# A change to a kernel

A Trainium2 kernel in Tile for eight cores. Each change is traced through the code before it is run; then its result is given, and at the end why.

## The inputs

From the reference program:

~~~python
D_MODEL = 1024
BATCH = 1
SEQ = 512
DEPTH = 1
DEC_BATCH = 1
DEC_SEQ = 1024
PAST_LEN = 128
HEAD_DIM = 64
N_HEADS = D_MODEL // HEAD_DIM
A_HEADS = N_HEADS // 2
A_KV_HEADS = 2
A_GROUP = A_HEADS // A_KV_HEADS
A_RADIUS = 128
B_HEADS = N_HEADS - A_HEADS
B_DILATIONS = ((128, 1), (512, 4), (2048, 16))
A_WIDTH = A_HEADS * HEAD_DIM
A_KV_WIDTH = A_KV_HEADS * HEAD_DIM
B_WIDTH = B_HEADS * HEAD_DIM
MIX_WIDTH = A_WIDTH + B_WIDTH
IN_WIDTH = A_WIDTH + 2 * A_KV_WIDTH + 3 * B_WIDTH
N_EXPERTS = 16
N_GROUPS = 4
EXPERTS_PER_GROUP = N_EXPERTS // N_GROUPS
TOP_K = 2
D_EXPERT = 256
D_SHARED = 256
DEEPNORM_ALPHA = (2 * DEPTH) ** 0.25
DEEPNORM_BETA = (8 * DEPTH) ** -0.25
LN_EPS = 1e-5
RMS_EPS = 1e-6
kernel_name = "hybrid_bidir_window_dilated_moe_encoder"
_drawn_inputs = setup_float32
def setup_float32(seed: int = 0) -> dict:
    key = jax.random.key(0)
    ks = jax.random.split(key, 22)
    nrm = jax.random.normal
    f32 = jnp.float32
    col_scale = jnp.concatenate([
        jnp.ones((A_WIDTH + A_KV_WIDTH,), f32),
        jnp.full((A_KV_WIDTH,), DEEPNORM_BETA, f32),
        jnp.ones((2 * B_WIDTH,), f32),
        jnp.full((B_WIDTH,), DEEPNORM_BETA, f32)])
    return {
        "x_prompt": nrm(ks[0], (BATCH, SEQ, D_MODEL), f32),
        "x_sample": nrm(ks[1], (DEC_BATCH, DEC_SEQ, D_MODEL), f32),
        "w_in": nrm(ks[2], (DEPTH, D_MODEL, IN_WIDTH), f32) * D_MODEL ** -0.5 * col_scale,
        "sink_a": nrm(ks[3], (DEPTH, A_HEADS), f32),
        "norm_a": 1.0 + 0.02 * nrm(ks[4], (DEPTH, A_WIDTH), f32),
        "norm_b": 1.0 + 0.02 * nrm(ks[5], (DEPTH, B_WIDTH), f32),
        "w_out": nrm(ks[6], (DEPTH, MIX_WIDTH, D_MODEL), f32) * MIX_WIDTH ** -0.5 * DEEPNORM_BETA,
        "ln1_g": 1.0 + 0.02 * nrm(ks[7], (DEPTH, D_MODEL), f32),
        "ln1_b": 0.02 * nrm(ks[8], (DEPTH, D_MODEL), f32),
        "w_router": nrm(ks[9], (D_MODEL, N_EXPERTS), f32) * D_MODEL ** -0.5,
        "router_bias": 0.01 * nrm(ks[10], (N_EXPERTS,), f32),
        "w_gate": nrm(ks[11], (DEPTH, N_EXPERTS, D_MODEL, D_EXPERT), f32) * D_MODEL ** -0.5,
        "w_up": nrm(ks[12], (DEPTH, N_EXPERTS, D_MODEL, D_EXPERT), f32) * D_MODEL ** -0.5,
        "w_down": nrm(ks[13], (DEPTH, N_EXPERTS, D_EXPERT, D_MODEL), f32) * D_EXPERT ** -0.5 * DEEPNORM_BETA,
        "ws_gate": nrm(ks[14], (DEPTH, D_MODEL, D_SHARED), f32) * D_MODEL ** -0.5,
        "ws_up": nrm(ks[15], (DEPTH, D_MODEL, D_SHARED), f32) * D_MODEL ** -0.5,
        "ws_down": nrm(ks[16], (DEPTH, D_SHARED, D_MODEL), f32) * D_SHARED ** -0.5 * DEEPNORM_BETA,
        "ln2_g": 1.0 + 0.02 * nrm(ks[17], (DEPTH, D_MODEL), f32),
        "ln2_b": 0.02 * nrm(ks[18], (DEPTH, D_MODEL), f32),
    }
def setup_float32(seed=0):
    import zlib
    import numpy as np
    out = dict(_drawn_inputs(seed))
    spreads = {}
    factors = {}
    for name, (base, spread) in spreads.items():
        noise = np.random.default_rng([zlib.crc32(name.encode()), seed]).standard_normal(out[name].shape)
        drawn = base * np.exp(spread * noise) if base else spread * noise
        out[name] = __import__('jax').numpy.asarray(drawn.astype(out[name].dtype))
    for name, factor in factors.items():
        out[name] = (out[name] * factor).astype(out[name].dtype)
    return out
def setup_inputs():
    return {k: jnp.asarray(v).astype(jnp.bfloat16) for k, v in setup_float32(0).items()}
~~~

## The kernel

This version passes the check below. Parts that the changes do not touch are left out, as marked.

~~~python
import contextlib
import ml_dtypes
import numpy as np
import concourse.bass as bass
from concourse import mybir
from concourse.replica_groups import get_cc_xor_peer_info
BF = mybir.dt.bfloat16
F32 = mybir.dt.float32
OP = mybir.AluOpType
AF = mybir.ActivationFunctionType
AX = mybir.AxisListType
ALL = ("core_a", "core_b", "hbm")
CAP = 48
ALPHA = 2.0 ** 0.25
GROUPS = [list(range(8))]
STREAM = {False: {}, True: {"stream": "slow"}}
TOK = ((0, 128), (1, 64))
# ... lines 18 to 70 left out
def kernel(tc, ins, outs):
    nc = tc.nc
    pid = nc.partition_id()
    V, A, P, T = nc.vector, nc.scalar, nc.gpsimd, nc.tensor
# ... lines 75 to 79 left out
    def attention_true_max(cp, mixT, qT, kv, vk, V1, sink, ident):
        with tc.psum_pool(name="tmp", bufs=2) as pp, tc.sbuf_pool(name="tms", bufs=2, side="right") as sb:
# ... lines 82 to 87 left out
            for hd in range(2):
                part = slice(64 * hd, 64 * hd + 64)
                keys = kv if hd == 0 else vk
                vals = slice(0, 64) if hd == 0 else slice(128, 192)
                bias = sb.tile([128, 1920], F32, name="bias", bufs=1)
                nc.sync.dma_start(out=bias[:], in_=ds_d[1 + hd])
                V.scalar_tensor_tensor(out=bias[:], in0=dist[:], scalar=slope[:, hd:hd + 1], in1=bias[:], op0=OP.mult, op1=OP.add)
                for seq in range(2):
                    base, L = 512 * seq, 512 * (seq + 1)
                    for qb in range(L // 128):
                        sm = sb.tile([128, 1024], F32, name="sm")
                        for c in range(0, L, 512):
                            ps = pp.tile([128, 512], F32, name="ps")
# ... lines 101 to 125 left out
    def body(slow, bad):
        A.preload_act_table_set("natural_log_exp_and_others")
        with tc.sbuf_pool(name="const", bufs=1) as cp:
# ... lines 129 to 136 left out
            xoT = cp.tile([128, 8, 192], BF, name="xoT")
# ... lines 138 to 156 left out
            g1T = cp.tile([128, 2, 8], BF, name="g1T")
# ... lines 158 to 165 left out
            ident = cb[:, 0:128]
            bd = cb[:, 128:256]
            ut = cb[:, 256:384]
# ... lines 169 to 172 left out
            ndiag = cf[:, 16:32].rearrange("p (i j) -> p i j", i=4)
# ... lines 174 to 184 left out
            lnp = cp.tile([128, 4, 1024], BF, name="lnp")
            for i, nm in enumerate(["ln1_g", "ln1_b", "ln2_g", "ln2_b"]):
                held.append(lambda i=i, nm=nm: nc.sync.dma_start(out=lnp[:, i, :], in_=ins[nm][0, :].partition_broadcast(128)))
            lnq = cp.tile([128, 4, 512], BF, name="lnq")
# ... lines 189 to 191 left out
            wsg = cp.tile([128, 8, 256], BF, name="wsg")
            wsu = cp.tile([128, 8, 256], BF, name="wsu")
            wsd = cp.tile([128, 2, 1024], BF, name="wsd")
            held.append(lambda: nc.sync.dma_start(out=wsg[:], in_=ins["ws_gate"][0].rearrange("(t p) f -> p t f", p=128)))
            held.append(lambda: nc.sync.dma_start(out=wsu[:], in_=ins["ws_up"][0].rearrange("(t p) f -> p t f", p=128)))
            held.append(lambda: nc.sync.dma_start(out=wsd[:], in_=ins["ws_down"][0].rearrange("(t p) f -> p t f", p=128)))
            wg = cp.tile([128, 2, 8, 256], BF, name="wg")
            wu = cp.tile([128, 2, 8, 256], BF, name="wu")
            wd = cp.tile([128, 2, 2, 1024], BF, name="wd")
            nrmf = cp.tile([128, 8], F32, name="nrmf")
            P.tensor_scalar(out=nrmf[:], in0=nrm[:], scalar1=1.0 / ALPHA, scalar2=None, op0=OP.mult)
# ... lines 203 to 210 stand in the diff
            V.memset(lzero[:], 0.0)
            lsink = cp.tile([128, 128], BF, name="lsink")
            V.memset(lsink[:], 0.0)
            V.tensor_copy(out=lsink[0:1, 64:128], in_=esink[0:1, :].to_broadcast([1, 64]))
            V.tensor_tensor(out=lsink[32:33, 64:128], in0=esink[32:33, :].to_broadcast([1, 64]), in1=lsink[0:1, 64:128], op=OP.subtract)
# ... lines 216 to 224 stand in the diff
            wl = cp.tile([128, 2, 16], BF, name="wl")
            wlr = cp.tile([128, 8, 32], BF, name="wlr")
            wlr2 = cp.tile([128, 8, 32], BF, name="wlr2")
            def a2a(dst, src, pat, kind="rearrange"):
                with tc.collective(replica_groups=GROUPS, shared_outs=[dst], sems=1, **STREAM[slow]) as cc:
                    (recv,) = cc.sems
                    inc = cc.remote_dma_broadcast_einops(dst, src, remote_sem=recv, **{kind: pat})
                    cc.wait_inc(recv, inc, acquire=[dst])
            def a2a_pieces(steps, dst, pat):
                with tc.collective(replica_groups=GROUPS, shared_outs=dst, sems=len(steps), **STREAM[slow]) as cc:
                    sent = []
                    for recv, step in zip(cc.sems, steps):
                        to, src = step()
                        sent.append((recv, cc.remote_dma_broadcast_einops(to, src, remote_sem=recv, rearrange=pat), to))
                    for recv, inc, to in sent:
                        cc.wait_inc(recv, inc, acquire=[to])
            def gather(cc, recv, dst, src, stores):
                for arm in tc.SwitchCoreId([mybir.EngineType.Pool, mybir.EngineType.SP], n=256):
                    rank = arm.logical % 8
                    if rank == 0:
                        cc.wait_entry_barrier(synchronizes=[dst])
                        total = 0
                        for r in range(1, 8):
                            total += bin(get_cc_xor_peer_info(arm.logical + r, r, node_id_4=arm.node_id_4).peer_dma_mask).count("1")
                        cc.wait_inc(recv, total, acquire=[dst])
                        for o, x in stores:
                            nc.sync.dma_start(out=o, in_=x)
                    else:
                        to = get_cc_xor_peer_info(arm.logical, rank, node_id_4=arm.node_id_4)
                        cc.remote_dma(dst[:, rank - 1:rank], src, remote_sem=recv, pid=to.peer_pid,
                                      routing_id=to.peer_routing_id, dma_engine_mask=to.peer_dma_mask)
            def transposes(dst, full, packed, ti):
                if ti == 0:
                    for t in range(8):
                        T.transpose(dst[:, t], full[:, t * 128:t * 128 + 128], ident)
                    return [(slice(4 * k, 4 * k + 4), dst[:, 4 * k:4 * k + 4]) for k in range(2)]
                for t in range(4):
                    T.transpose(dst[:, 2 * t:2 * t + 2].rearrange("p a n -> p (a n)"), packed[:, t * 128:t * 128 + 128], ident)
                return [(slice(4 * k, 4 * k + 4), dst[:].rearrange("p (t k) n -> p k t n", k=2)[:, k]) for k in range(2)]
            last_pv = []
            def keep_warm(pool, n, tag, after):
                w = pool.tile([128, 512], F32, name="warm", tag=tag)
                with tc.issue_after(after.ins):
                    for _ in range(n):
                        T.matmul(w[:], lzero[:], ones[:], start=True, stop=True)
            def hold(dma, ins):
                tc.add_manual_dep(dma.ins, ins.ins.name, mybir.DependencyInfo(mybir.DependencyClass.Sync, mybir.DependencyReason.DATA), reason="after the exchange")
# ... lines 272 to 288 left out
            with tc.psum_pool(name="pj", bufs=2) as pj, tc.psum_pool(name="sp", bufs=3) as sp, \
# ... lines 290 to 295 left out
                for g in range(2):
                    ps = pj.tile([128, 192], F32, name="kvp", tag="pj")
# ... lines 298 to 305 left out
                def project(ch):
                    c = slice(ch * 512, ch * 512 + 512)
                    for g, dst in ((0, qT), (1, vk)):
                        ps = pj.tile([128, 512], F32, name="proj", tag="pj")
# ... lines 310 to 351 left out
                def head_b(seq):
# ... lines 353 to 378 left out
                    else:
                        ps = []
# ... lines 381 to 416 left out
                got_kv = P.tensor_copy(out=kv[:, 0:512].rearrange("p (j c) -> p j c", c=8), in_=kvr[:, :, 128:192].rearrange("p c j -> p j c"))
# ... lines 418 to 421 left out
                vtrans(V1[:, 4:12, 128:192], [vk[:, i * 128:i * 128 + 128] for i in range(4, 12)], lo_)
                woT = ap.tile([128, 8, 128], BF, name="woT")
                pst = pj.tile([128, 8, 128], BF, name="wot", tag="pj")
# ... lines 425 to 441 stand in the diff
                    hold(load(), arrived)
                if not slow:
                    head_b(1)
                vtrans(V1[:, :, 0:64], [kv[:, i * 128:i * 128 + 128] for i in range(12)], hi_)
                if not slow:
# ... lines 447 to 453 stand in the diff
            gsum = cp.tile([128, 2], F32, name="gsum")
            V.tensor_reduce(out=gsum[:, 0:1], in_=guard[:], axis=AX.X, op=OP.add)
# ... lines 456 to 461 stand in the diff
                sc = mp.tile([128, 2, 16], F32, name="sc")
                def halves_of(z, ti):
                    return [z[:, 0], z[:, 1]] if ti == 0 else [z[:]]
                def moments(parts, mv):
                    st = mp.tile([128, 2, 6], F32, name="st", bufs=2)
                    for h, part in enumerate(parts):
                        V.bn_stats(out=st[:, h], in_=part)
                    if len(parts) == 1:
                        P.tensor_copy(out=st[0:64, 1], in_=st[64:128, 0])
                        V.tensor_copy(out=st[64:128, 1], in_=st[0:64, 0])
                    V.bn_aggr(out=mv, in_=st[:])
# ... lines 473 to 494 stand in the diff
                sq = mp.tile([128, 8, 192], BF, name="sq")
                mxn = mp.tile([128, 8, 192], BF, name="mxn")
                rstd = mp.tile([128, 192], F32, name="rstd")
                bi = mp.tile([128, 2, 16], F32, name="bi")
                mask = mp.tile([128, 2, 16], BF, name="mask")
                gates = mp.tile([128, 2, 16], F32, name="gates")
                pm1 = mp.tile([128, 2, 16], BF, name="pm1")
                S = mp.tile([128, 2, 2, 8, CAP], BF, name="S")
# ... lines 503 to 507 left out
                def build_s(e, rd):
                    for ti in range(2):
                        V.tensor_tensor(
                            out=S[:, e, ti], in0=iota1[:, rd * CAP:rd * CAP + CAP].unsqueeze(1).to_broadcast([128, 8, CAP]),
                            in1=pm1[:, ti].rearrange("p (s e) -> p s e", e=2)[:, :, e:e + 1].to_broadcast([128, 8, CAP]), op=OP.is_equal)
                silus = []
                def swiglu(out, pg, pu, shape, scale=None):
                    t = mp.tile([128] + shape, BF, name="sw%d" % shape[-1], bufs=2)
                    silus.append(A.activation(out=t[:], in_=pg, func=AF.Silu))
                    if scale is None:
                        V.tensor_tensor(out=out, in0=t[:], in1=pu, op=OP.mult)
                    else:
                        V.scalar_tensor_tensor(out=out, in0=t[:], scalar=scale, in1=pu, op0=OP.mult, op1=OP.mult)
# ... lines 521 to 562 stand in the diff
                            T.matmul(zps[0][:, h], l, wo[:, r, h * 512:h * 512 + 512], start=False, stop=(r == 7), skip_group_check=True)
                        T.matmul(lg[0], l, wlr2[:, r], start=False, stop=(r == 7), skip_group_check=True)
                    for r in range(8):
# ... lines 566 to 585 stand in the diff
                    def rank_parts(src, n, nm, eng):
                        cmp = mp.tile([128, n, 4, 4], BF, name="cmp" + nm)
# ... lines 588 to 594 stand in the diff
                    def rank_finish(cmp, eq, n, nm):
                        rk = mp.tile([128, n, 4], F32, name="rk" + nm)
                        V.tensor_tensor(out=cmp[:], in0=cmp[:], in1=eq[:], op=OP.add)
                        V.tensor_reduce(out=rk[:], in_=cmp[:], axis=AX.X, op=OP.add)
                        return rk
                    b8 = bi[:].rearrange("p t (g i) -> p (t g) i", i=4)
                    pr = mp.tile([128, 8, 4, 4], F32, name="pr")
                    V.tensor_tensor(out=pr[:], in0=b8.unsqueeze(2).to_broadcast([128, 8, 4, 4]), in1=b8.unsqueeze(3).to_broadcast([128, 8, 4, 4]), op=OP.add)
# ... lines 603 to 609 stand in the diff
                    gsel = mp.tile([128, 8], F32, name="gsel")
                    V.tensor_scalar(out=gsel[:], in0=rkg[:].rearrange("p t g -> p (t g)"), scalar1=0.5, scalar2=None, op0=OP.is_lt)
                    V.scalar_tensor_tensor(out=mask[:].rearrange("p t (g i) -> p (t g) i", i=4), in0=rk[:], scalar=1.5,
                                           in1=gsel[:].unsqueeze(2).to_broadcast([128, 8, 4]), op0=OP.is_lt, op1=OP.mult)
# ... lines 614 to 624 stand in the diff
                    V.tensor_tensor(out=gv[:], in0=sc[:], in1=mask[:], op=OP.mult)
                    V.tensor_reduce(out=gden[:], in_=gv[:], axis=AX.X, op=OP.add)
                    V.reciprocal(out=gden[:], in_=gden[:])
                    V.scalar_tensor_tensor(out=gates[:], in0=gv[:], scalar=1.0 / ALPHA, in1=gden[:].unsqueeze(2).to_broadcast([128, 2, 16]), op0=OP.mult, op1=OP.mult)
                def count_bad(pool):
                    V.tensor_reduce(out=badv[:, 0:1], in_=pm1[:].rearrange("p t e -> p (t e)"), axis=AX.X, op=OP.max)
                    V.tensor_scalar(out=badv[:, 1:2], in0=badv[:, 0:1], scalar1=CAP + 0.5, scalar2=None, op0=OP.is_gt)
                    V.tensor_tensor(out=badv[:, 2:3], in0=badv[:, 1:2], in1=gsum[:, 1:2], op=OP.subtract)
                    V.tensor_scalar(out=badb[:], in0=badv[:, 2:3], scalar1=1.0, scalar2=None, op0=OP.add)
                    badp = pool.tile([128, 1], F32, name="badp", bufs=1)
                    T.matmul(badp[:], ones[:, 0:128], badb[:], start=True, stop=True)
                    V.tensor_copy(out=badc[:], in_=badp[:].to_broadcast([128, 2]))
                G = mp.tile([128, 8, 192], BF, name="G")
                h = mp.tile([128, 2, 2, 8, 64], BF, name="h")
                P.memset(h[:], 0.0)
                Ys = mp.tile([128, 8, 1024], BF, name="Ys")
                Yr = mp.tile([128, 8, 1024], BF, name="Yr")
# ... lines 642 to 657 stand in the diff
                    o1, o0 = outs[1][0].rearrange("(p r) d -> p r d", p=128), outs[0][0].rearrange("(p r) d -> p r d", p=64)
# ... lines 659 to 666 stand in the diff
                                nc.sync.dma_start(out=o, in_=x)
                        return
# ... lines 669 to 686 stand in the diff
                    XS = [qp.tile([128, 8, 8 * CAP + 2 * e], BF, name="XS%d" % e) for e in range(2)]
                    XR = [qp.tile([128, 8, 8 * CAP + 2 * e], BF, name="XR%d" % e) for e in range(2)]
                    def slot_view(X):
                        return X[:, :, 0:8 * CAP].rearrange("p s (t c) -> p s t c", c=CAP)
                    with tc.psum_pool(name="dp", bufs=4) as dp:
                        def dispatch(e):
                            if rd + e:
                                build_s(e, rd)
# ... lines 695 to 706 stand in the diff
                                P.tensor_copy(out=XS[1][:, :, 8 * CAP:8 * CAP + 2], in_=badc[:].unsqueeze(1).to_broadcast([128, 8, 2]))
# ... lines 708 to 728 stand in the diff
                            for ft in range(2):
                                pg = ep2.tile([128, 8, CAP], F32, name="pg")
                                pu = ep2.tile([128, 8, CAP], F32, name="pu")
                                for t in range(8):
                                    T.matmul(pg[:], wg[:, e, t, ft * 128:ft * 128 + 128], xr[:, :, t, :], start=(t == 0), stop=(t == 7))
                                for t in range(8):
                                    T.matmul(pu[:], wu[:, e, t, ft * 128:ft * 128 + 128], xr[:, :, t, :], start=(t == 0), stop=(t == 7))
                                swiglu(h[:, e, ft, :, 0:CAP], pg[:], pu[:], [8, CAP])
                    if not slow:
                        badf = mp.tile([128, 1], F32, name="badf")
# ... lines 739 to 751 stand in the diff
                                py = yp.tile([128, 512], F32, name="py")
                                for e in range(2):
                                    for ft in range(2):
                                        T.matmul(py[e * 64:e * 64 + 64, 0:m], h[:, e, ft, s], wd[:, e, ft, pc], start=(ft == 0), stop=(ft == 1))
                                if s % 2:
                                    V.tensor_copy(out=Ys[:, s, pc], in_=py[:, 0:m])
                                else:
                                    A.copy(out=Ys[:, s, pc], in_=py[:, 0:m])
                            return Yr[:, :, pc], Ys[:, :, pc]
                        a2a_pieces([lambda pc=pc: experts_down(pc) for pc in PIECES], [Yr[:]], "R p S d -> S p R d")
                        if rd == 0:
                            for hf in range(2):
                                hsl = slice(hf * 512, hf * 512 + 512)
                                T.matmul(zc[hf][:], ident, x1b[:, hsl], start=True, stop=False, skip_group_check=True)
                                for ft in range(2):
                                    T.matmul(zc[hf][:], hs[:, ft, 0:128], wsd[:, ft, hsl], start=False, stop=False, skip_group_check=True)
                            T.matmul(zc[2][:], ident, x1p[:], start=True, stop=False, skip_group_check=True)
                            for ft in range(2):
                                both_halves(zc[2], hs[:, ft, 128:192], wsd[:, ft, 0:512], wsd[:, ft, 512:1024], False, False)
# ... lines 771 to 777 stand in the diff
                                else:
# ... lines 779 to 784 stand in the diff
        unsafe = nc.values_load(bad[0:1, 0:1], min_val=0, max_val=4096)
        with tc.If(unsafe > 0):
            body(True, bad)
~~~

## The check

Each version is built for the chip and then run in the instruction-level simulator with its race detector on. The run must end, and the outputs must be finite and agree with the reference within bounds. A version can fail by a data race, a semaphore race, a deadlock, NaN or inf, wrong values, a read of memory that it has not written, or a refusal by the build. The simulator fills memory that was never written with NaN and refuses most reads of bytes that still belong to an earlier tile. Tile gives a tile its slot at its first write; tiles of one tag take their slots in the order in which the code first writes them, while other ready work may be reordered; a deadlock over slots is found when the kernel is built.

## Change 1, to the kernel above

~~~diff
--- before.py
+++ after.py
@@ -203,8 +203,8 @@
             esink = cp.tile([128, 1], F32, name="esink")
             A.activation(out=esink[:], in_=sink[:], func=AF.Exp)
             eps = cp.tile([128, 2], F32, name="eps")
+            P.memset(eps[:, 1:2], 1e-5 / ALPHA ** 2)
             P.memset(eps[:, 0:1], 1e-6)
-            P.memset(eps[:, 1:2], 1e-5 / ALPHA ** 2)
             ones = cp.tile([128, 512], BF, name="ones")
             V.memset(ones[:], 1.0)
             lzero = cp.tile([128, 128], BF, name="lzero")
@@ -216,9 +216,12 @@
             rw32 = cp.tile([128, 2, 8, 16], F32, name="rw32")
             for i in range(2):
                 P.tensor_tensor(out=rw32[:, i], in0=wr[:], in1=g1T[:, i].unsqueeze(2).to_broadcast([128, 8, 16]), op=OP.mult)
-            rw = cp.tile([128, 2, 2, 8, 16], BF, name="rw")
-            P.tensor_copy(out=rw[:, 0], in_=rw32[:])
-            P.tensor_tensor(out=rw[:, 1], in0=rw32[:], in1=rw[:, 0], op=OP.subtract)
+            rwu = cp.tile([128, 2, 2, 8, 16], BF, name="rwu")
+            P.tensor_copy(out=rwu[:, 0], in_=rw32[:])
+            P.tensor_tensor(out=rwu[:, 1], in0=rw32[:], in1=rwu[:, 0], op=OP.subtract)
+            rw = cp.tile([128, 2, 8, 16], BF, name="rw")
+            g1f = cp.tile([128, 2, 8], F32, name="g1f")
+            P.tensor_copy(out=g1f[:], in_=g1T[:])
             mixT = cp.tile([128, 8, 192], BF, name="mixT")
             mx = cp.tile([128, 8, 192], BF, name="mx")
             cs = cp.tile([128, 2, 16], F32, name="cs")
@@ -425,17 +428,20 @@
                 for t in range(8):
                     T.transpose(pst[:, t], wor[:, t * 128:t * 128 + 128], ident)
                 V.tensor_copy(out=woT[:], in_=pst[:])
+                pc = pj.tile([128, 2, 16], F32, name="pc", tag="pj")
+                for t in range(8):
+                    for k in range(2):
+                        T.matmul(pc[:], ones[:, 0:128], rwu[:, k, :, t], start=(t + k == 0), stop=(t + k == 8))
+                V.tensor_copy(out=cs[:], in_=pc[:])
+                V.scalar_tensor_tensor(out=rw32[:, 0], in0=cs[:, 0].unsqueeze(1).to_broadcast([128, 8, 16]), scalar=-1.0 / 1024, in1=rw32[:, 0], op0=OP.mult, op1=OP.add)
+                V.tensor_copy(out=rw[:, 0], in_=rw32[:, 0])
+                V.tensor_tensor(out=rw[:, 1], in0=rw32[:, 0], in1=rw[:, 0], op=OP.subtract)
                 pw = pj.tile([128, 16], F32, name="pw", tag="pj")
                 for t in range(8):
                     for k in range(2):
-                        T.matmul(pw[:], woT[:, t], rw[:, k, 0, t], start=(t + k == 0), stop=(t + k == 8))
+                        T.matmul(pw[:], woT[:, t], rw[:, k, t], start=(t + k == 0), stop=(t + k == 8))
                 V.tensor_copy(out=wl[:, 0], in_=pw[:])
                 V.tensor_tensor(out=wl[:, 1], in0=pw[:], in1=wl[:, 0], op=OP.subtract)
-                pc = pj.tile([128, 2, 16], F32, name="pc", tag="pj")
-                for t in range(8):
-                    for k in range(2):
-                        T.matmul(pc[:], ones[:, 0:128], rw[:, k, :, t], start=(t + k == 0), stop=(t + k == 8))
-                V.tensor_copy(out=cs[:], in_=pc[:])
                 a2a(wlr[:], wl[:].rearrange("p a e -> p (a e)"), "R p c -> S p R c", "repeat")
                 arrived = P.tensor_copy(out=wlr2[:], in_=wlr[:])
                 for load in held[2:]:
@@ -447,7 +453,7 @@
                     head_a(0)
                 if not slow:
                     head_a(1)
-                    keep_warm(pj, 12, "pj", last_pv[-1])
+                    keep_warm(pj, 4, "pj", last_pv[-1])
             if slow:
                 attention_true_max(cp, mixT, qT, kv, vk, V1, sink, ident)
             att_stack.close()
@@ -456,6 +462,8 @@
             V.tensor_scalar(out=gsum[:, 1:2], in0=gsum[:, 0:1], scalar1=1e13, scalar2=None, op0=OP.is_lt)
             a2a(mx[:], mixT[:], "R p S t -> S p R t")
             with tc.sbuf_pool(name="moe", bufs=1) as mp:
+                zn0 = mp.tile([128, 1024], BF, name="zn0")
+                zn1 = mp.tile([128, 512], BF, name="zn1")
                 x1b = mp.tile([128, 1024], BF, name="x1b")
                 x1p = mp.tile([128, 512], BF, name="x1p")
                 x1T = mp.tile([128, 8, 192], BF, name="x1T")
@@ -473,22 +481,24 @@
                 def rsqrt_of(mv, rs, nm):
                     A.activation(out=rs, in_=mv[:, :, 1], func=AF.Ln, bias=eps[:, 1:2])
                     A.activation(out=rs, in_=rs, func=AF.Exp, scale=-0.5)
-                    P.tensor_tensor(out=nm, in0=mv[:, :, 0], in1=rs, op=OP.mult)
-                    P.tensor_scalar(out=nm, in0=nm, scalar1=-1.0, scalar2=None, op0=OP.mult)
-                def stats(parts):
+                    V.scalar_tensor_tensor(out=nm, in0=mv[:, :, 0], scalar=-1.0, in1=rs, op0=OP.mult, op1=OP.mult)
+                def weigh(zn, prm, g, b, out, hs_, eng):
+                    eng.tensor_tensor(out=out[:, hs_], in0=zn[:, hs_], in1=prm[:, g, hs_], op=OP.mult)
+                    eng.tensor_tensor(out=out[:, hs_], in0=out[:, hs_], in1=prm[:, b, hs_], op=OP.add)
+                def layer_norm2(parts, out):
                     mv = mp.tile([128, 1, 2], F32, name="mv", bufs=2)
                     rs = mp.tile([128, 2], F32, name="rs", bufs=2)
+                    zn = mp.tile([128, 1024], BF, name="zn", bufs=2)
                     moments(parts, mv[:, 0])
                     rsqrt_of(mv, rs[:, 0:1], rs[:, 1:2])
-                    return rs[:, 0:1], rs[:, 1:2]
-                def normalise(parts, rs, nm, g, b, out, eng):
-                    zn = mp.tile([128, 1024], BF, name="zn", bufs=2)
-                    prm = lnp if len(parts) == 2 else lnq
                     for h, part in enumerate(parts):
                         hs_ = slice(h * 512, h * 512 + 512)
-                        A.activation(out=zn[:, hs_], in_=part, func=AF.Identity, scale=rs, bias=nm)
-                        eng.tensor_tensor(out=zn[:, hs_], in0=zn[:, hs_], in1=prm[:, g, hs_], op=OP.mult)
-                        eng.tensor_tensor(out=out[:, hs_], in0=zn[:, hs_], in1=prm[:, b, hs_], op=OP.add)
+                        if h == 0:
+                            V.tensor_scalar(out=zn[:, hs_], in0=part, scalar1=mv[:, 0, 0:1], scalar2=rs[:, 0:1], op0=OP.subtract, op1=OP.mult)
+                        else:
+                            A.activation(out=zn[:, hs_], in_=part, func=AF.Identity, scale=rs[:, 0:1], bias=rs[:, 1:2])
+                        weigh(zn, lnp if len(parts) == 2 else lnq, 2, 3, out, hs_, V)
+                        yield hs_
                 def both_halves(z, lhsT, rhs0, rhs1, start, stop):
                     T.matmul(z[0:64], lhsT, rhs0, start=start, stop=stop, skip_group_check=True)
                     return T.matmul(z[64:128], lhsT, rhs1, start=start, stop=stop, skip_group_check=True)
@@ -521,42 +531,45 @@
                 hs = mp.tile([128, 2, 192], BF, name="hs")
                 def shared_expert(pool, after):
                     for ti, n in TOK:
-                        xtp = pool.tile([128, 8, n], BF, name="xtp", tag="tr", bufs=1)
-                        for t, part in transposes(xtp, x1b, x1p, ti):
-                            A.copy(out=x1T[:, t, ti * 128:ti * 128 + n], in_=part)
+                        xtp = pool.tile([128, 8, n], BF, name="xtp", tag="z%d" % ti)
+                        for slabs, part in transposes(xtp, zn0, zn1, ti):
+                            for i, t in enumerate(range(slabs.start, slabs.stop)):
+                                A.activation(out=x1T[:, t, ti * 128:ti * 128 + n], in_=part[:, i], func=AF.Identity, scale=g1f[:, 0, t:t + 1], bias=g1f[:, 1, t:t + 1])
                     for ft in range(2):
-                        pgu = pool.tile([128, 2, 192], F32, name="pgu", tag="sh", bufs=2)
-                        for k, w in enumerate((wsg, wsu)):
-                            for t in range(8):
-                                T.matmul(pgu[:, k], w[:, t, ft * 128:ft * 128 + 128], x1T[:, t], start=(t == 0), stop=(t == 7))
-                        with tc.issue_after(after.ins):
-                            swiglu(hs[:, ft], pgu[:, 0], pgu[:, 1], [192], 1.0 / ALPHA)
+                        pgu = pool.tile([128, 2, 192], F32, name="pgu", tag=("z2", "z0")[ft])
+                        with contextlib.ExitStack() as order:
+                            if ft:
+                                order.enter_context(tc.issue_after(after.ins))
+                            for k, w in enumerate((wsg, wsu)):
+                                for t in range(8):
+                                    T.matmul(pgu[:, k], w[:, t, ft * 128:ft * 128 + 128], x1T[:, t], start=(t == 0), stop=(t == 7))
+                        swiglu(hs[:, ft], pgu[:, 0], pgu[:, 1], [192], 1.0 / ALPHA)
                 shared_pool = contextlib.ExitStack()
                 shp = shared_pool.enter_context(tc.psum_pool(name="shp", bufs=1))
                 with tc.psum_pool(name="zp", bufs=1) as zp:
                     zps = [zp.tile([128, 2, 512], F32, name="zps0"), zp.tile([128, 512], F32, name="zps1")]
                     lgt = zp.tile([128, 2, 2, 16], F32, name="lgt")
                     lg = [lgt[:, i] for i in range(2)]
-                    first = V.tensor_tensor(out=sq[:, 0:4], in0=mx[:, 0:4], in1=mx[:, 0:4], op=OP.mult)
+                    first = V.tensor_tensor(out=sq[:, 0:5], in0=mx[:, 0:5], in1=mx[:, 0:5], op=OP.mult)
                     for e in range(2):
                         for w, src, pat in ((wg, "w_gate", "(t p) f -> p t f"), (wu, "w_up", "(t p) f -> p t f"), (wd, "w_down", "(t p) f -> p t f")):
                             hold(nc.sync.dma_start(out=w[:, e], in_=ins[src][0, e].rearrange(pat, p=128)), first)
-                    A.activation(out=sq[:, 4:8], in_=mx[:, 4:8], func=AF.Square)
-                    ms = zp.tile([128, 512], F32, name="ms", tag="ms")
-                    for r in range(8):
-                        last_ms = T.matmul(ms[:, 0:192], bd, sq[:, r], start=(r == 0), stop=(r == 7))
+                    A.activation(out=sq[:, 5:8], in_=mx[:, 5:8], func=AF.Square)
                     for h in range(2):
                         T.matmul(zps[0][:, h], ident, x0[:, h * 512:h * 512 + 512], start=True, stop=False, skip_group_check=True)
                     T.matmul(zps[1][:], ident, x0p[:], start=True, stop=False, skip_group_check=True)
                     T.matmul(lgt[:].rearrange("p t k e -> p (t k e)"), lzero[:], ones[:, 0:64], start=True, stop=False, skip_group_check=True)
                     for t in range(8):
-                        T.matmul(lg[0], xoT[:, t, 0:128], rw[:, :, 0, t], start=False, stop=False, skip_group_check=True)
-                        both_halves(lg[1], xoT[:, t, 128:192], rw[:, :, 0, t], rw[:, :, 0, t], False, False)
+                        T.matmul(lg[0], xoT[:, t, 0:128], rw[:, :, t], start=False, stop=False, skip_group_check=True)
+                        both_halves(lg[1], xoT[:, t, 128:192], rw[:, :, t], rw[:, :, t], False, False)
+                    ms = zp.tile([128, 512], F32, name="ms", tag="ms")
+                    for r in range(8):
+                        last_ms = T.matmul(ms[:, 0:192], bd, sq[:, r], start=(r == 0), stop=(r == 7))
                     A.activation(out=rstd[:], in_=ms[:, 0:192], func=AF.Ln, bias=eps[:, 0:1])
                     A.activation(out=rstd[:], in_=rstd[:], func=AF.Exp, scale=-0.5)
                     for r in range(8):
                         V.scalar_tensor_tensor(out=mxn[:, r], in0=mx[:, r], scalar=nrmf[:, r:r + 1], in1=rstd[:], op0=OP.mult, op1=OP.mult)
-                    keep_warm(shp, 6, "tr", last_ms)
+                    keep_warm(shp, 5, "z0", last_ms)
                     for r in range(8):
                         l = mxn[:, r, 0:128]
                         for h in range(2):
@@ -566,20 +579,20 @@
                         l = mxn[:, r, 128:192]
                         both_halves(zps[1], l, wo[:, r, 0:512], wo[:, r, 512:1024], False, r == 7)
                         last_z = both_halves(lg[1], l, wlr2[:, r], wlr2[:, r], False, r == 7)
-                    keep_warm(shp, 12, "tr", last_z)
+                    keep_warm(shp, 12, "z0", last_z)
                     mv = mp.tile([128, 2, 2], F32, name="mv1")
                     rs = mp.tile([128, 2, 2], F32, name="rs1")
                     for ti in range(2):
                         moments(halves_of(zps[ti], ti), mv[:, ti])
                     rsqrt_of(mv, rs[:, 0], rs[:, 1])
                     l1 = mp.tile([128, 2, 16], F32, name="l1")
-                    l2 = mp.tile([128, 2, 16], F32, name="l2")
                     V.tensor_reduce(out=l1[:], in_=lgt[:].rearrange("p t k e -> p t e k"), axis=AX.X, op=OP.add)
-                    V.tensor_tensor(out=l2[:], in0=mv[:, :, 0:1].to_broadcast([128, 2, 16]), in1=cs[:, 0].unsqueeze(1).to_broadcast([128, 2, 16]), op=OP.mult)
-                    V.tensor_tensor(out=l1[:], in0=l1[:], in1=l2[:], op=OP.subtract)
                     V.tensor_tensor(out=l1[:], in0=l1[:], in1=rs[:, 0].unsqueeze(2).to_broadcast([128, 2, 16]), op=OP.mult)
                     V.tensor_tensor(out=l1[:], in0=l1[:], in1=cs[:, 1].unsqueeze(1).to_broadcast([128, 2, 16]), op=OP.add)
                     sig = A.activation(out=sc[:], in_=l1[:], func=AF.Exp, scale=-1.0)
+                    for h in range(2):
+                        A.activation(out=zn0[:, h * 512:h * 512 + 512], in_=zps[0][:, h], func=AF.Identity, scale=rs[:, 0, 0:1], bias=rs[:, 1, 0:1])
+                    A.activation(out=zn1[:], in_=zps[1][:], func=AF.Identity, scale=rs[:, 0, 1:2], bias=rs[:, 1, 1:2])
                     V.tensor_scalar(out=sc[:], in0=sc[:], scalar1=1.0, scalar2=None, op0=OP.add)
                     V.reciprocal(out=sc[:], in_=sc[:])
                     V.tensor_tensor(out=bi[:], in0=sc[:], in1=rb[:].unsqueeze(1).to_broadcast([128, 2, 16]), op=OP.add)
@@ -588,7 +601,7 @@
                         eq = mp.tile([128, n, 4, 4], BF, name="eq" + nm)
                         bj = src.unsqueeze(2).to_broadcast([128, n, 4, 4])
                         bi_ = src.unsqueeze(3).to_broadcast([128, n, 4, 4])
-                        V.tensor_tensor(out=eq[:], in0=bj, in1=bi_, op=OP.is_equal)
+                        eng.tensor_tensor(out=eq[:], in0=bj, in1=bi_, op=OP.is_equal)
                         eng.tensor_tensor(out=eq[:], in0=eq[:], in1=tri.unsqueeze(1).to_broadcast([128, n, 4, 4]), op=OP.mult)
                         V.tensor_tensor(out=cmp[:], in0=bj, in1=bi_, op=OP.is_gt)
                         return cmp, eq
@@ -603,7 +616,7 @@
                     V.tensor_tensor(out=pr[:], in0=pr[:], in1=ndiag.unsqueeze(1).to_broadcast([128, 8, 4, 4]), op=OP.add)
                     gs = mp.tile([128, 2, 4], F32, name="gs")
                     V.tensor_reduce(out=gs[:].rearrange("p t g -> p (t g)"), in_=pr[:], axis=AX.XY, op=OP.max)
-                    cmp, eq = rank_parts(b8, 8, "a", V)
+                    cmp, eq = rank_parts(b8, 8, "a", P)
                     cmpg, eqg = rank_parts(gs[:], 2, "g", V)
                     rk = rank_finish(cmp, eq, 8, "a")
                     rkg = rank_finish(cmpg, eqg, 2, "g")
@@ -614,11 +627,13 @@
                     pos = zp.tile([128, 2, 16], F32, name="pos", tag="ms")
                     T.matmul(pos[:, 0], ut, mask[:, 0], start=True, stop=True)
                     T.matmul(pos[:, 1], ones[:, 0:128], mask[:, 0], start=True, stop=False, skip_group_check=True)
-                    both_halves(pos[:, 1], ut[0:64, 0:64], mask[0:64, 1], mask[0:64, 1], False, True)
+                    last_pos = both_halves(pos[:, 1], ut[0:64, 0:64], mask[0:64, 1], mask[0:64, 1], False, True)
                     V.scalar_tensor_tensor(out=pm1[:], in0=pos[:], scalar=1.0, in1=mask[:], op0=OP.add, op1=OP.mult)
                     build_s(0, 0)
-                    for ti in range(2):
-                        normalise(halves_of(zps[ti], ti), rs[:, 0, ti:ti + 1], rs[:, 1, ti:ti + 1], 0, 1, (x1b, x1p)[ti], (P, V)[ti])
+                    shared_expert(shp, last_pos)
+                    for h in range(2):
+                        weigh(zn0, lnp, 0, 1, x1b, slice(512 * h, 512 * h + 512), P)
+                    weigh(zn1, lnq, 0, 1, x1p, slice(0, 512), P)
                 gv = mp.tile([128, 2, 16], F32, name="gv")
                 gden = mp.tile([128, 2], F32, name="gden")
                 def make_gates():
@@ -642,16 +657,13 @@
                 fin = mp.tile([128, 1024], BF, name="fin")
                 finp = mp.tile([128, 512], BF, name="finp")
                 PIECES = (slice(0, 512), slice(512, 768), slice(768, 1024))
-                def combine(z, start):
-                    for pc in PIECES:
-                        hf, c = pc.start // 512, slice(pc.start % 512, pc.start % 512 + pc.stop - pc.start)
+                def combine(z, start, i):
+                    for c in [slice(0, 512)] if i == 0 else [slice(0, 256), slice(256, 512)]:
                         for r in range(8):
-                            T.matmul(z[hf][:, c], G[:, r, 0:128], Yr[:, r, pc], start=(start and r == 0), stop=(r == 7), skip_group_check=True)
-                    for k in range(2):
-                        for pc in PIECES[k:1 + 2 * k]:
-                            c = slice(pc.start % 512, pc.start % 512 + pc.stop - pc.start)
-                            for r in range(8):
-                                T.matmul(z[2][64 * k:64 * k + 64, c], G[:, r, 128:192], Yr[:, r, pc], start=(start and r == 0), stop=(r == 7), skip_group_check=True)
+                            for k in range(2) if i == 2 else [i]:
+                                rows = slice(64 * k, 64 * k + 64) if i == 2 else slice(0, 128)
+                                T.matmul(z[i][rows, c], G[:, r, 128:192] if i == 2 else G[:, r, 0:128], Yr[:, r, 512 * k + c.start:512 * k + c.stop],
+                                         start=(start and r == 0), stop=(r == 7), skip_group_check=True)
                 def halves(ap, x):
                     return [(ap[:, :, 512 * k:512 * k + 512], x[64 * k:64 * k + 64]) for k in range(2)]
                 def output(z, fq):
@@ -659,8 +671,8 @@
                     if slow:
                         for ti in range(2):
                             f = (fin, finp)[ti]
-                            parts = [z[0][:], z[1][:]] if ti == 0 else [z[2][:]]
-                            normalise(parts, *stats(parts), 2, 3, f, V)
+                            for _ in layer_norm2([z[0][:], z[1][:]] if ti == 0 else [z[2][:]], f):
+                                pass
                             full = fq.tile([128, 8, 1024 - 512 * ti], BF, name="full%d" % ti)
                             a2a(full[:], f[:], "R p d -> S p R d", "repeat")
                             for o, x in ([(o1, full[:])] if ti == 0 else halves(o0, full)):
@@ -669,18 +681,15 @@
                     FS = fq.tile([128, 7, 1024], BF, name="FS")
                     FP = fq.tile([128, 7, 512], BF, name="FP")
                     with tc.collective(replica_groups=GROUPS, shared_outs=[FS[:], FP[:]], sems=3) as cc:
-                        combine(z, False)
-                        for ti in range(2):
-                            parts = [z[0][:], z[1][:]] if ti == 0 else [z[2][:]]
-                            normalise(parts, *stats(parts), 2, 3, (fin, finp)[ti], V)
-                            if ti == 0:
-                                for k in range(2):
-                                    c = slice(512 * k, 512 * k + 512)
-                                    own = fin[:, c].unsqueeze(1)
-                                    gather(cc, cc.sems[k], FS[:, :, c], own, [(o1[:, 0:1, c], own), (o1[:, 1:8, c], FS[:, :, c])])
-                            else:
-                                own = finp[:].unsqueeze(1)
-                                gather(cc, cc.sems[2], FP[:], own, halves(o0[:, 0:1], own) + halves(o0[:, 1:8], FP[:]))
+                        combine(z, False, 0)
+                        combine(z, False, 2)
+                        combine(z, False, 1)
+                        for _ in layer_norm2([z[2][:]], finp):
+                            own = finp[:].unsqueeze(1)
+                            gather(cc, cc.sems[2], FP[:], own, halves(o0[:, 0:1], own) + halves(o0[:, 1:8], FP[:]))
+                        for k, c in enumerate(layer_norm2([z[0][:], z[1][:]], fin)):
+                            own = fin[:, c].unsqueeze(1)
+                            gather(cc, cc.sems[k], FS[:, :, c], own, [(o1[:, 0:1, c], own), (o1[:, 1:8, c], FS[:, :, c])])
                 for rd in range(4 if slow else 1):
                     mid = contextlib.ExitStack()
                     qp = mid.enter_context(tc.sbuf_pool(name="mid", bufs=1, side="right"))
@@ -695,12 +704,12 @@
                             for t in range(4):
                                 ps = [dp.tile([128, 8, CAP], F32, name="disp") for _ in range(2)]
                                 for k in range(2):
-                                    T.matmul(ps[k][:], x1b[:, (t + 4 * k) * 128:(t + 4 * k) * 128 + 128], S[:, e, 0], start=True, stop=False)
+                                    T.matmul(ps[k][:], zn0[:, (t + 4 * k) * 128:(t + 4 * k) * 128 + 128], S[:, e, 0], start=True, stop=False)
                                 for k in range(2):
                                     part = slice(64 * k, 64 * k + 64)
-                                    T.matmul(ps[k][:], x1p[part, t * 128:t * 128 + 128], S[part, e, 1], start=False, stop=True)
-                                A.copy(out=slot_view(XS[e])[:, :, t, :], in_=ps[0][:])
-                                V.tensor_copy(out=slot_view(XS[e])[:, :, t + 4, :], in_=ps[1][:])
+                                    T.matmul(ps[k][:], zn1[part, t * 128:t * 128 + 128], S[part, e, 1], start=False, stop=True)
+                                A.activation(out=slot_view(XS[e])[:, :, t, :], in_=ps[0][:], func=AF.Identity, scale=g1f[:, 0, t:t + 1], bias=g1f[:, 1, t:t + 1])
+                                V.tensor_scalar(out=slot_view(XS[e])[:, :, t + 4, :], in0=ps[1][:], scalar1=g1f[:, 0, t + 4:t + 5], scalar2=g1f[:, 1, t + 4:t + 5], op0=OP.mult, op1=OP.add)
                             if e == 1:
                                 if rd == 0:
                                     count_bad(dp)
@@ -708,21 +717,19 @@
                             return XR[e][:], XS[e][:]
                         a2a_pieces([lambda e=e: dispatch(e) for e in range(2)], [XR[e][:] for e in range(2)], "R p S c -> S p R c")
                         if rd == 0:
-                            shared_expert(shp, sig)
-                    if rd == 0:
-                        make_gates()
-                    Sg = qp.tile([128, 2, 8, 2, 64], BF, name="Sg")
-                    P.memset(Sg[:], 0.0)
-                    for e in range(2):
-                        for ti in range(2):
-                            V.tensor_tensor(
-                                out=Sg[:, ti, :, e, 0:CAP], in0=S[:, e, ti],
-                                in1=gates[:, ti].rearrange("p (s e) -> p s e", e=2)[:, :, e:e + 1].to_broadcast([128, 8, CAP]), op=OP.mult)
-                    for ti, n in TOK:
-                        gt = shp.tile([128, 8, n], BF, name="gt", tag="tr", bufs=1)
-                        for r in range(8):
-                            T.transpose(gt[:, r], Sg[0:n, ti, r].rearrange("p e c -> p (e c)"), ident[0:n, 0:n])
-                        V.tensor_copy(out=G[:, :, ti * 128:ti * 128 + n], in_=gt[:])
+                            make_gates()
+                        Sg = qp.tile([128, 2, 8, 2, 64], BF, name="Sg")
+                        P.memset(Sg[:], 0.0)
+                        for e in range(2):
+                            for ti in range(2):
+                                V.tensor_tensor(
+                                    out=Sg[:, ti, :, e, 0:CAP], in0=S[:, e, ti],
+                                    in1=gates[:, ti].rearrange("p (s e) -> p s e", e=2)[:, :, e:e + 1].to_broadcast([128, 8, CAP]), op=OP.mult)
+                        for ti, n in TOK:
+                            gt = dp.tile([128, 8, n], BF, name="gt", bufs=1)
+                            for r in range(8):
+                                T.transpose(gt[:, r], Sg[0:n, ti, r].rearrange("p e c -> p (e c)"), ident[0:n, 0:n])
+                            V.tensor_copy(out=G[:, :, ti * 128:ti * 128 + n], in_=gt[:])
                     with tc.psum_pool(name="ep2", bufs=2) as ep2:
                         for e in range(2):
                             xr = slot_view(XR[e])
@@ -739,13 +746,11 @@
                         V.tensor_reduce(out=badf[:], in_=XR[1][:, :, 8 * CAP:8 * CAP + 1].rearrange("p s o -> p (s o)"), axis=AX.X, op=OP.add)
                         V.tensor_copy(out=bad[:], in_=badf[:])
                     mid.close()
-                    if rd == (3 if slow else 0):
-                        shared_pool.close()
-                    with tc.psum_pool(name="yp", bufs=2 if slow else 4) as yp, tc.psum_pool(name="cpz", bufs=1) as cz, \
+                    with tc.psum_pool(name="yp", bufs=2 if slow else 4) as yp, \
                             tc.sbuf_pool(name="fin", bufs=1, side="right") as fq:
                         with tc.issue_after(silus[-1].ins):
                             A.preload_act_table_set("natural_log_exp_and_others")
-                        zc = [cz.tile([128, 512], F32, name="zc%d" % i) for i in range(3)]
+                        zc = [shp.tile([128, 512], F32, name="zc%d" % i, tag="z%d" % ((i + 1) % 3)) for i in range(3)]
                         def experts_down(pc):
                             m = pc.stop - pc.start
                             for s in range(8):
@@ -771,7 +776,8 @@
                         if not slow:
                             output(zc, fq)
                         else:
-                            combine(zc, rd > 0)
+                            for i in range(3):
+                                combine(zc, rd > 0, i)
                             for i in range(3):
                                 if rd == 0:
                                     V.tensor_copy(out=zacc[i][:], in_=zc[i][:])
@@ -779,6 +785,7 @@
                                     V.tensor_tensor(out=zacc[i][:], in0=zacc[i][:], in1=zc[i][:], op=OP.add)
                             if rd == 3:
                                 output(zacc, fq)
+                shared_pool.close()
     with tc.sbuf_pool(name="flag", bufs=1) as flp:
         bad = flp.tile([128, 1], mybir.dt.int32, name="bad")
         body(False, bad)
~~~

### Trace

1. Hunks in order.
 - eps: the two memsets swap places; they hit different columns.
 - rw split: `rwu` [128,2,2,8,16] BF, `rw` [128,2,8,16] BF and `g1f` [128,2,8] F32 appear in `const`.
 - pj block: `pc` is computed before `pw`, `rw32[:, 0]` is centred, and `rw` is written there.
 - keep_warm count goes from 12 to 4.
 - moe: `zn0` and `zn1` are added.
 - rsqrt_of uses one VectorE op; `weigh` and the generator `layer_norm2` replace `stats` and `normalise`.
 - shared_expert: PSUM tags become z0, z1, z2, and affine copies use `g1f`.
 - z phase: sq splits 5/3, ms moves, logits use the centred `rw`, and `l2` is gone.
 - rank_parts("a") goes to GpSimd.
 - shared_expert moves before the dispatch; x1b and x1p are weighed on GpSimd.
 - combine takes an index; output reorders the pieces.
 - dispatch multiplies zn0 and zn1, with the affine on evacuation.
 - make_gates, Sg and gt move inside the `dp` pool; gt changes from `shp.tile` to `dp.tile(..., bufs=1)`.
 - `shared_pool.close()` moves to the end; zc uses shp tags.

2. Eps swap: `eps[:, 0:1]` and `eps[:, 1:2]` are both still written before their Ln reads. It closes on disjoint columns.

3. Is the centring exact, and is `rw` written before it is read? `pc` sums `rwu[:, k, :, t]` for t=0..7, k=0..1. Start is at t+k=0 only and stop at t+k=8, which only (7,1) reaches. Every partition of `cs[:, 0]` then holds the sum of gamma·w over 1024 rows.
 `rw32[:, 0]` becomes gw - cs/1024, and `rw` holds its high and low halves. Since sum(z)·cs/1024 equals mean(z)·cs, the removed `l2` subtraction is already inside the weights. `wl` uses the same `rw`, so the out-projection share is centred too. `cs[:, 1]` still carries the bias term. `rw` is written before `pw` and before the `lg` matmuls. This closes by algebra.

4. Does the affine after the one-hot matmul corrupt empty slots? An empty column gives 0·g + b = b, not 0. The receiver's h is finite there, and `Sg` is a product with S, so G is zero for that slot. Used slots get zn·g + b, which is the former x1b. `g1f` is F32 [128,2,8], and `g1f[:, 0, t:t + 1]` matches features t·128+p. `slot_view(XS[e])` is filled for t and t+4, with t=0..3. Values hold.

5. Engine legality. `eng.tensor_tensor(... is_equal)` on GpSimd reads `bi`, which is SBUF; `weigh` on GpSimd reads zn0, lnp and zn1, lnq, all SBUF. The VectorE `tensor_scalar` in layer_norm2 has one PSUM tensor input and two F32 pointer scalars, mv and rs, which share a dtype as the Trainium skill's VectorE page requires. `st` and `mv` are written before they are read. Nothing is found here.

6. PSUM while zp is open. zps0 is 2·512·4 = 4096 bytes, 2 banks; zps1 1; lgt 1; tag "ms" 1 (ms and pos share it). That is 5. shp is bufs=1 with tags z0, z1, z2: xtp for ti=0 is 8·128·2 = 2048 bytes, xtp for ti=1 1024 bytes, pgu 2·192·4 = 1536 bytes, warm 2048 bytes. Each is one bank, so 3. Total 8 of the 8 banks given by the Trainium skill's page "PSUM — Partial Sum Buffer". It fits exactly.

7. Do the z tags cycle? z0: warm, warm, xtp(0), pgu(1), later zc2. z1: xtp(1), zc0. z2: pgu(0), zc1. Each earlier tile's last reader (the evacuation into x1T or the swiglu) depends on nothing from the next holder. pgu(1) waits on xtp(0)'s copies into x1T, which precede it. There is no cycle.

8. PSUM while `dp` is open. `dp = tc.psum_pool(name="dp", bufs=4)`. Its tiles are:
 - `disp`: [128,8,48] F32 = 1536 bytes, one bank each, four buffers: 4 banks.
 - `badp` from `count_bad(dp)`: `pool.tile([128, 1], F32, name="badp", bufs=1)`, padded to a bank: 1. The call sits under `if rd == 0`, in both bodies.
 - `gt`: `dp.tile([128, 8, n], BF, name="gt", bufs=1)`, 8·128·2 = 2048 bytes: 1.
 That is 6 banks in dp.

9. Is shp still open then? `shared_pool.close()` now stands after the round loop, and zc is drawn from shp later, so z0, z1 and z2 hold 3 banks through the dispatch. The sum is 6 + 3 = 9 banks against 8.
 Before the change, dp held 4 + 1 = 5 and shp held tr 1 + sh 2 = 3, exactly 8; gt shared shp's "tr". The move gives gt a tag of its own in dp, and nothing leaves: disp keeps four buffers and badp its own tag.

10. Could gt share a slot with badp or disp? Slots are shared per tag; the names gt, badp and disp differ and none passes a `tag`. Could shp be smaller in that phase? All three tags are already written by shared_expert ahead of the dispatch, and shp is not closed. zp is closed by its `with` before make_gates is defined, so it does not add, and it frees nothing beyond the 5 banks that dp now exceeds by one.

11. Later phases: ep2 has pg and pu with 2 buffers each, 4 + 3 = 7. yp has 4 (2 in slow) + 3 = 7. Those fit, so the shortage belongs to dp alone.

12. Combine. For i=1 or 2 with start on rd > 0, the second column half's start clears the written bits of the bank, but the first half's eight ranks are already summed, so no sum is lost. For i=2 the two k halves sit in different quadrants. In the fast body, start is False and zc is seeded by `ident` matmuls. This closes.

13. Weighing: the arithmetic, tags and engine rules hold where printed. The dispatch pool and shp together ask for nine PSUM banks, which does not depend on any schedule and is met when space is laid out, before any run. The forecast is a refusal by the build for lack of PSUM space. The remaining doubt is whether the allocator reserves badp and gt for the pool's whole life.

Verdict before the run: the build refuses it (chance of passing: 10 in 100).

### Result

The version was refused by the build.

~~~text
AssertionError: tensor_tensor on nc.gpsimd: is_equal with in0 dt.float32, in1 dt.float32 and out dt.bfloat16 has no Pool-engine datapath: with a floating-point out the Pool engine runs only pow, or add, subtract and mult on floating-point inputs (neuron-cc: NCC_IBIR766 "the Pool engine only supports pow/add/subtract/mult for float TensorTensor", or NCC_IXCG966 / NCC_IXCG083 when in0 is a 32- or 64-bit integer); use nc.vector.tensor_tensor
~~~

## Trying a fix

The message refuses `is_equal` on `nc.gpsimd` with float32 inputs and bfloat16 out: with a floating-point out the Pool engine has only pow, add, subtract and mult. The `is_equal` line in `rank_parts` now uses `eng`, and the "a" call passes `P`; its source is `b8`, a view of the F32 tile `bi`, and `eq` is BF. Step 5 checked only the memory space. The comparison must return to VectorE; the multiply by `tri` may stay on GpSimd, and so may the adds and multiplies of `weigh`. The build stopped before the fault of step 9 could show: `disp` 4, `badp` 1, `gt` 1 and the three shp tags ask for 9 banks of 8. Letting `gt` take the one slot of `badp` keeps it in `dp` and saves that bank.

~~~diff
--- before.py
+++ after.py
@@ -602,5 +602,5 @@
                         bj = src.unsqueeze(2).to_broadcast([128, n, 4, 4])
                         bi_ = src.unsqueeze(3).to_broadcast([128, n, 4, 4])
-                        eng.tensor_tensor(out=eq[:], in0=bj, in1=bi_, op=OP.is_equal)
+                        V.tensor_tensor(out=eq[:], in0=bj, in1=bi_, op=OP.is_equal)
                         eng.tensor_tensor(out=eq[:], in0=eq[:], in1=tri.unsqueeze(1).to_broadcast([128, n, 4, 4]), op=OP.mult)
                         V.tensor_tensor(out=cmp[:], in0=bj, in1=bi_, op=OP.is_gt)
@@ -727,5 +727,5 @@
                                     in1=gates[:, ti].rearrange("p (s e) -> p s e", e=2)[:, :, e:e + 1].to_broadcast([128, 8, CAP]), op=OP.mult)
                         for ti, n in TOK:
-                            gt = dp.tile([128, 8, n], BF, name="gt", bufs=1)
+                            gt = dp.tile([128, 8, n], BF, name="gt", tag="badp", bufs=1)
                             for r in range(8):
                                 T.transpose(gt[:, r], Sg[0:n, ti, r].rearrange("p e c -> p (e c)"), ident[0:n, 0:n])
~~~

VectorE ran this `is_equal` before the change, and the Pool multiply is in the permitted set. With the shared tag, `dp` holds 5 banks and shp 3, exactly 8. The first `gt` waits only for the copy of `badp` into `badc`, and the second for the copy of the first into `G`; neither copy needs a later holder, so no cycle forms. The remaining risk is the SBUF total with `zn0`, `zn1` and `rwu` added, beside some left-out line. Chance of passing: 77 in 100.

The patched version passed the check.

The run confirms that the two edits together pass the check; the patched version was not run on a chip. The first edit cures the refused instruction at the cost of the comparison's move to GpSimd. The second makes `gt` wait for the reader of `badp`. "The build stopped before the fault of step 9 could show" is not proven: no run tried nine banks alone, so the need for the shared tag rests on the count.

## Why change 1 failed

The deciding rule comes from the message: what Pool may run in a `tensor_tensor` depends on the operation together with the dtypes, and a comparison written to a floating-point tile is outside its list.

Before the change the line was written `V.tensor_tensor` and the "a" call also passed V; the first alone was enough to protect it. Because the changed line takes its engine from `eng`, the "g" call, which still passes V, was not at fault.

On a chip. The build refuses this version, so no program exists and nothing reaches a chip.

The trace in hindsight. The forecast of a refusal was right, but its cause was wrong: the message reports an operation that GpSimd lacks, not PSUM space.

Step 5 is false where it says "Nothing is found here": it checked that `bi` is in SBUF and not whether Pool runs the operation. Step 13 is false in saying that the engine rules hold and in forecasting "a refusal by the build for lack of PSUM space".

The count in steps 8 and 9 stands on recount: dp 6 plus shp 3 makes 9 against 8. In the patched version `gt` shares the slot of `badp`, which gives 4 + 1 + 3 = 8. The excess was not run alone, so the doubt in step 13 about what the allocator reserves stays open.

To carry over. When a change moves an elementwise instruction to GpSimd, check its operation and its input and output dtypes against what Pool runs, besides checking that the operands are in SBUF: a `tensor_tensor` comparison with a floating-point output is refused.
